# A change to a kernel

A Trainium2 kernel in Tile. Each change is traced through the code before it is run; then its result is given, and at the end why.

## The inputs

From the reference program:

~~~python
D_MODEL = 1024
BATCH = 1
SEQ = 1024
DEPTH = 1
HEAD_DIM = 64
NSA_HEADS = 8
NSA_KV_GROUPS = 2
NSA_WIDTH = NSA_HEADS * HEAD_DIM
CMP_STRIDE = 16
CMP_BLOCK = 2 * CMP_STRIDE
CMP_HIDDEN = 128
SLC_BLOCK = 64
SLC_TOPN = 16
NSA_WINDOW = 512
SLC_QUERY_BLOCK = 64
SWA_HEADS = 4
SWA_KV_HEADS = 2
SWA_WIDTH = SWA_HEADS * HEAD_DIM
SWA_WINDOW = 128
RWKV_HEADS = 4
RWKV_WIDTH = RWKV_HEADS * HEAD_DIM
DECAY_LORA = 64
ICLR_LORA = 64
VRES_LORA = 32
RWKV_SHIFT_WIDTH = 3 * RWKV_WIDTH + DECAY_LORA + ICLR_LORA
N_BRANCHES = 3
QUERY_BLOCK = 128
NORM_EPS = 1e-6
GN_EPS = 64e-5
NEG_INF = -1e30
FORCE = 1e9
F32 = jnp.float32
N_IN = sum(size for _, size in IN_SEGMENTS)
kernel_name = "hybrid_nsa_swa_rwkv7_gated_parallel"
_first_inputs = setup_inputs
_narrow_inputs = setup_inputs
~~~

The reference program's inputs, by name, type and shape:

~~~text
x: float32 [1, 1024, 1024]
norm_g: float32 [1, 1024]
w_in: float32 [1, 1024, 6808]
b_merge: float32 [1, 3, 1024]
cmp_pe_k: float32 [1, 32, 64]
cmp_w1_k: float32 [1, 2048, 128]
cmp_w2_k: float32 [1, 128, 64]
cmp_pe_v: float32 [1, 32, 64]
cmp_w1_v: float32 [1, 2048, 128]
cmp_w2_v: float32 [1, 128, 64]
swa_sinks: float32 [1, 4]
rwkv_mu: float32 [1, 896]
rwkv_w0: float32 [1, 256]
rwkv_w2: float32 [1, 64, 256]
rwkv_a0: float32 [1, 256]
rwkv_a2: float32 [1, 64, 256]
rwkv_k_k: float32 [1, 256]
rwkv_k_a: float32 [1, 256]
rwkv_r_k: float32 [1, 4, 64]
rwkv_ln_w: float32 [1, 256]
rwkv_ln_b: float32 [1, 256]
rwkv_v0: float32 [0, 256]
rwkv_v1: float32 [0, 256, 32]
rwkv_v2: float32 [0, 32, 256]
proj_a: float32 [1, 512, 1024]
proj_b: float32 [1, 256, 1024]
proj_c: float32 [1, 256, 1024]
w_out: float32 [1, 1024, 1024]
final_g: float32 [1024]
~~~

## The kernel

This version passes the check below. Parts that the changes do not touch are left out, as marked.

~~~python
import math
from contextlib import ExitStack
import concourse.bass as bass
import concourse.tile as tile
from concourse import mybir
from concourse._compat import with_exitstack
from concourse.masks import make_identity
F32 = mybir.dt.float32
F32R = mybir.dt.float32r
BF16 = mybir.dt.bfloat16
AF = mybir.ActivationFunctionType
OP = mybir.AluOpType
AX = mybir.AxisListType
PSUM = bass.MemoryType.PSUM
P = 128
T = 1024
D = 1024
KT = D // P
NH = 512
NB = T // P
CH = 64
NCH = T // CH
HB = CH // 2
G_LORA = (5200, 7440)
G_KK = (3870, 9360)
G_GM = (1390, 840)
G_BK = (600, 600)
G_UV = (190, 280)
G_INV = (15000, 16500)
G_P1 = (1680, 2800)
G_CH = (640, 1040)
G_GN = (2500, 3250)
G_V, G_CM = 5600, 2880
G_Q, G_SCORE, G_OWN, G_FIRST, G_LAST = (1510, 90, 1110), (500, 950, 950), 390, (780, 1390, 1330), (480, 1140, 700)
TB, LATE = 6, 4
CP = 1
WR, WB = 512, 2
G_0, WP, PSP = 0, 1, 0
START = "x:0 wa:0-2 x:1 wa:2-8 k0:0-2 x:2 k0:2-8 x:3 z6 x:4 x:5 x:6 x:7"
SE = 0
RQ = 512
ORDER = (0, 1, 2, 3, 4, 5, 6, 7)
PB, NMB, LAG = 6, 4, 6
NEG = -1e30
LINE = 64
NORM_EPS = 1e-6
GN_EPS = 64e-5
DEC = math.exp(-0.5)
OFF = dict(a_q=0, kv_cmp=512, kv_slc=768, kv_win=1024, gate=1280, a_z=1304, b_q=1816,
           b_kv=2072, b_z=2328, c_shift=2584, c_z=3480, merge=3736)
W_TILES, W_COLS = {}, []
def _tile(name, *ranges):
    W_TILES[name] = len(W_COLS)
    W_COLS.append(ranges)
_tile("wa", (OFF["c_shift"] + 768, 128))
for _p in range(2):
    for _i, _n in enumerate("rkv"):
# ... lines 58 to 76 left out
V_COLS = [(OFF["kv_slc"] + 128, 64), (OFF["kv_win"] + 128, 64),
          (OFF["kv_slc"] + 192, 64), (OFF["kv_win"] + 192, 64),
          (OFF["b_kv"] + 128, 128), (OFF["gate"], 24)]
NV = sum(n for _, n in V_COLS)
VSET = {("slc", 0): 0, ("win", 0): 1, ("slc", 1): 2, ("win", 1): 3, ("b", 0): 4, ("b", 1): 5}
VEC = dict(norm_g=0, b_merge=8, mu_wa=32, mu_r=33, mu_k=35, mu_v=37, w0=39, a0=41, k_k=43,
           k_a=45, r_k=47, ln_w=49, ln_b=51)
NVEC = 53
class Stream:
    def __init__(self):
        self.tasks = []
        self.open = False
        self.due = 0.0
    def add(self, *gens):
        self.tasks += gens
    def run(self, ns):
        self.due += ns
        while self.due > 0 and self.tasks:
            self.open = True
            try:
                self.due -= next(self.tasks[0])
            except StopIteration:
                self.tasks.pop(0)
                self.open = False
    def first(self, *gens):
        i = int(self.open)
        self.tasks[i:i] = gens
    def need(self, *gens):
        while any(g in self.tasks for g in gens):
            dense(self.tasks.pop(0))
            self.open = False
    def finish(self):
        if self.open:
            dense(self.tasks.pop(0))
            self.open = False
    def drain(self):
        self.run(1e12)
def dense(gen):
    for _ in gen:
        pass
def lined(pool, cols, **kw):
    n = LINE // 4
    return pool.tile([P, (cols + n - 1) // n * n], F32, **kw)[:, 0:cols]
@with_exitstack
def trunk(ctx, tc, a, out):
    nc = tc.nc
    pe, act, dve, pool = nc.tensor, nc.scalar, nc.vector, nc.gpsimd
    cst = ctx.enter_context(tc.tile_pool(name="cst", bufs=1))
    edge = ctx.enter_context(tc.tile_pool(name="edge", bufs=1, side="right"))
    rowok = edge.tile([P, 8], F32, name="rowok")[:, 0:1]
    xh_stack = ctx.enter_context(ExitStack())
    xhp = xh_stack.enter_context(tc.tile_pool(name="xh", bufs=1, side="right"))
    wst = ctx.enter_context(tc.tile_pool(name="wst", bufs=2))
    pj_stack = ctx.enter_context(ExitStack())
    gst = pj_stack.enter_context(tc.tile_pool(name="gst", bufs=2))
    pj = pj_stack.enter_context(tc.tile_pool(name="pj", bufs=2, space=PSUM))
    vec = lined(cst, NVEC, name="vec")
    nc.scalar.dma_start(vec, a["vec"])
    eps = lined(cst, 2, name="eps")
    dve.memset(eps[:, 0:1], NORM_EPS)
    dve.memset(eps[:, 1:2], GN_EPS)
    def col(name, i=0, t=vec):
        return t[:, VEC[name] + i:VEC[name] + i + 1]
    def split_w(src, n):
        hi, lo = wst.tile([P, n], F32R, name="wh"), wst.tile([P, n], F32R, name="wl")
        if not isinstance(src, list):
            src = [src[:, i:i + WR] for i in range(0, n, WR)]
        c1 = 0
        for piece in src:
            c = slice(c1, c1 + piece.shape[-1])
            c1 = c.stop
            load_w(wst.tile([P, WR], F32, name="wr", bufs=WB)[:, 0:piece.shape[-1]], piece, hi[:, c], lo[:, c])
        return hi, lo
    def load_w(raw, src, hi, lo):
        nc.sync.dma_start(raw, src)
        act.activation(hi, raw, AF.Copy)
        weng[0].tensor_sub(lo, raw, hi.bitcast(F32))
    weng = [dve]
    x_hi = xhp.tile([P, KT, T], F32R, name="x_hi")
    x_lo = xhp.tile([P, KT, T], F32R, name="x_lo")
    ident = cst.tile([P, P], F32, name="ident")
    make_identity(nc, ident)
    def mm3(ps, lhs, rhs, n):
        cost = max(107.0, ps.shape[-1] / 2.4)
        for k in range(n):
            lh, ll = lhs(k)
            rh, rl = rhs(k)
            pe.matmul(ps, lh, rh, start=k == 0, stop=False)
            yield cost
            pe.matmul(ps, lh, rl, start=False, stop=False)
            yield cost
            pe.matmul(ps, ll, rh, start=False, stop=k == n - 1)
            yield cost
    def weights(name):
        return [w.rearrange("p (k n) -> p k n", k=KT) for w in split_w(a["w"][W_TILES[name]], KT * P)]
    def product(hi, lo, ts, ps):
        return mm3(ps, lambda k: (hi[:, k], lo[:, k]), lambda k: (x_hi[:, k, ts], x_lo[:, k, ts]), KT)
    def project(name, evac, w=None):
        hi, lo = w or weights(name)
        for h in range(2):
            ts = slice(h * NH, (h + 1) * NH)
            ps = pj.tile([P, NH], F32, name="pj")
            yield from product(hi, lo, ts, ps)
            evac(h, ts, ps)
    y_scr = tc.dram_tile([2, P, T], F32, name="y_scr")
    o_scr = tc.dram_tile([3, 4, 64, T], F32, name="o_scr")
    z_scr = tc.dram_tile([8, P, T], F32, name="z_scr")
    g_scr = [[tc.dram_tile([2, P, T], F32, name=f"g_scr{b}{m}") for m in range(4)] for b in range(3)]
    def zgate(i):
        def evac(h, ts, ps):
            t = gst.tile([P, NH], F32, name="gs")
            act.activation(t, ps, AF.Tanh, scale=0.5)
            dve.scalar_tensor_tensor(t, t, 1.0, ps, op0=OP.add, op1=OP.mult)
            nc.sync.dma_start(z_scr[i, :, ts], t)
        return f"z{i}", evac
    def mgate(br, m):
        def evac(h, ts, ps):
            t = gst.tile([P, NH], F32, name="gs")
            act.activation(t, ps, AF.Tanh, bias=col("b_merge", 8 * br + m, hvec), scale=0.5)
            nc.sync.dma_start(g_scr[br][m // 2][m % 2, :, ts], t)
        return f"m{br}{m}", evac
    fill = Stream()
    hvec = lined(cst, NVEC, name="hvec")
    dve.tensor_scalar(hvec, vec, 0.5, None, op0=OP.mult)
    first = {}
    pj0_stack = ExitStack()
    pj0 = pj0_stack.enter_context(tc.tile_pool(name="pj0", bufs=1, space=PSUM))
    with tc.tile_pool(name="x0", bufs=1) as x0, tc.tile_pool(name="x0p", bufs=1, space=PSUM) as x0p:
        names, xrs = ("wa", "k0"), []
        ws = {n: [x0.tile([P, KT * P], F32R, name=f"w{i}{n}") for i in range(2)] for n in names}
        act.activation(lined(x0, 1, name="warm"), eps[:, 0:1], AF.Sqrt)
        for step in START.split():
            what, *c = step.split(":")
            if what == "x":
                xrs.append(x0.tile([P, D], F32, name="xr", bufs=6))
                nc.sync.dma_start(xrs[-1], a["x"][len(xrs) * P - P:len(xrs) * P])
            elif what in names:
                c0, c1 = [int(i) for i in c[0].split("-")]
                c = slice(c0 * P, c1 * P)
                load_w(x0.tile([P, (c1 - c0) * P], F32, name=f"raw{step}"), a["w"][W_TILES[what]][:, c], ws[what][0][:, c], ws[what][1][:, c])
            else:
                w6 = weights(what)
        for n in names:
            for h in range(2):
                first[n, h] = pj0.tile([P, NH], F32, name=f"p{n}{h}")
        def normalised(i):
            ts = slice(2 * i * P, 2 * i * P + 2 * P)
            for xr in xrs[2 * i:2 * i + 2]:
                ss = lined(x0, 2, name="ss", bufs=4)
                act.activation(x0.tile([P, D], F32, name="sq", bufs=2), xr, AF.Square, accum_out=ss[:, 0:1])
                act.activation(ss[:, 1:2], ss[:, 0:1], AF.Sqrt, bias=eps[:, 0:1], scale=1.0 / D)
                dve.reciprocal(ss[:, 1:2], ss[:, 1:2])
                dve.tensor_scalar(xr, xr, ss[:, 1:2], None, op0=OP.mult)
            for k2 in range(0, KT, 2):
                tr = x0p.tile([P, 2, 2, P], F32, name="tr", bufs=2)
                for j in range(2):
                    for b in range(2):
                        pe.transpose(tr[:, j, b], xrs[2 * i + b][:, (k2 + j) * P:(k2 + j + 1) * P], ident)
                for j in range(2):
                    k, t = k2 + j, tr[:, j].rearrange("p b t -> p (b t)")
                    act.activation(x_hi[:, k, ts], t, AF.Copy, scale=col("norm_g", k))
                    dve.scalar_tensor_tensor(x_lo[:, k, ts], t, col("norm_g", k), x_hi[:, k, ts].bitcast(F32),
                                             op0=OP.mult, op1=OP.subtract)
        def begun(i):
            h, o = divmod(i, 2)
            ts = slice(2 * i * P, 2 * i * P + 2 * P)
            for k in range(KT):
                for n in names:
                    ps = first[n, h][:, 2 * o * P:2 * o * P + 2 * P]
                    hi, lo = [w[:, k * P:(k + 1) * P] for w in ws[n]]
                    pe.matmul(ps, hi, x_hi[:, k, ts], start=k == 0, stop=False, skip_group_check=True)
                    pe.matmul(ps, lo, x_hi[:, k, ts], start=False, stop=False, skip_group_check=True)
                    pe.matmul(ps, hi, x_lo[:, k, ts], start=False, stop=k == KT - 1, skip_group_check=True)
        fill.add(project(*zgate(6), w6))
        normalised(0)
        for i in range(4):
# ... lines 253 to 255 left out
            if i == 1:
                fill.run(5000)
    identb = cst.tile([P, P], BF16, name="identb")
    pool.tensor_copy(identb, ident)
    blk1 = cst.tile([P, P], F32R, name="blk1")
    with tc.tile_pool(name="blk", bufs=1) as bp:
        blk0 = bp.tile([P, P], F32, name="blk0")
        pool.memset(blk0, 0.0)
        pool.memset(blk0[0:64, 0:64], 1.0)
        pool.memset(blk0[64:128, 64:128], 1.0)
        pool.tensor_copy(blk1, blk0)
    caus = cst.tile([P, P], BF16, name="caus")
    pool.memset(caus, 0.0)
    pool.affine_select(caus, caus, pattern=[[-1, P]], compare_op=OP.is_ge, fill=NEG, base=0,
                       channel_multiplier=1)
    cmpm = cst.tile([P, NB, 64], BF16, name="cmpm")
# ... lines 272 to 274 left out
    seen = cst.tile([P, P], F32, name="seen")
# ... lines 276 to 279 left out
    pool.affine_select(rowok, rowok, pattern=[[0, 1]], compare_op=OP.is_ge, fill=0.0, base=-31,
                       channel_multiplier=1)
    fill.add(*[project(*zgate(i)) for i in (7, 4, 5, 0, 1, 2, 3)])
    fill.add(*[project(*mgate(b, m)) for b in (2, 0, 1) for m in range(8)])
    rwkv(tc, a, first, pj0_stack, ident, blk1, vec, hvec, eps, col, project, fill, y_scr, z_scr)
    weng[0] = (dve, pool)[WP]
    attention(tc, a, gst, ident, identb, caus, seen, cmpm, rowok, project, mm3, x_hi, x_lo, fill, o_scr)
    fill.drain()
    weng[0] = dve
    pj_stack.close()
    xh_stack.close()
    finish(tc, a, out, eps, split_w, mm3, wst, y_scr, o_scr, z_scr, g_scr)
def rwkv(tc, a, first, pj0_stack, ident, blk1, vec, hvec, eps, col, project, fill, y_scr, z_scr):
    nc = tc.nc
    pe, act, dve, pool = nc.tensor, nc.scalar, nc.vector, nc.gpsimd
    with ExitStack() as st:
        big = st.enter_context(tc.tile_pool(name="rk", bufs=1))
        tmp = st.enter_context(tc.tile_pool(name="rkt", bufs=1))
        def t4(name):
            return tmp.tile([P, T], F32R if name in ("hi", "lo") else F32, name=name, tag="t4", bufs=9)
        def head_sums(ps, hi, lo):
            pe.matmul(ps, blk1, hi, start=True, stop=False)
            pe.matmul(ps, blk1, lo, start=False, stop=True)
        def lower(i, lo, x, hi):
            (dve, pool)[SE >> i & 1].tensor_sub(lo, x, hi.bitcast(F32))
        gmask = big.tile([P, 2, CH], F32, name="gmask")
        pool.memset(gmask, 1.0)
# ... lines 307 to 310 left out
        keep = big.tile([P, NCH, CH], BF16, name="keep")
        pool.memset(keep, 1.0)
        pool.memset(keep[:, :, 0:1], 0.0)
        wa2 = big.tile([P, 256], F32, name="wa2")
        nc.scalar.dma_start(wa2, a["wa2"])
        def shifted(name, mu, out_tile):
            z = lined(tmp, T + 1, name="z")
            pool.memset(z[:, 0:1], 0.0)
            def evac(h, ts, ps):
                act.activation(z[:, 1 + h * NH:1 + (h + 1) * NH], ps, AF.Copy)
            if (name, 0) in first:
                for h in range(2):
                    evac(h, slice(h * NH, (h + 1) * NH), first[name, h])
            else:
                fill.finish()
                dense(project(name, evac))
            d = t4("d")
            pool.tensor_sub(d, z[:, 0:T], z[:, 1:T + 1])
            dve.scalar_tensor_tensor(out_tile, d, mu, z[:, 1:T + 1], op0=OP.mult, op1=OP.add)
        wa = big.tile([P, T], F32, name="wa")
        shifted("wa", col("mu_wa"), wa)
        act.activation(wa[0:64], wa[0:64], AF.Tanh)
        xk0 = t4("xk")
        shifted("k0", col("mu_k", 0), xk0)
        pj0_stack.close()
        ps_g = st.enter_context(tc.tile_pool(name="rkg", bufs=4, space=PSUM))
        ps_c = st.enter_context(tc.tile_pool(name="rkc", bufs=1, space=PSUM))
        fill.run(G_0)
        for p in range(2):
            if p == 0:
                xk = xk0
            else:
                xk = t4("xk")
                shifted(f"k{p}", col("mu_k", p), xk)
            slw, ai = t4("lora"), t4("lora")
            psl = [[ps_g.tile([P, NH], F32, name="g") for h in range(2)] for j in range(2)]
            for h in range(2):
                for j in range(2):
                    rs = slice(64 * j, 64 * j + 64)
                    pe.matmul(psl[j][h], wa2[rs, p * P:(p + 1) * P], wa[rs, h * NH:(h + 1) * NH], start=True, stop=True)
            for j, (o, b) in enumerate(((slw, "w0"), (ai, "a0"))):
                for h in range(2):
                    act.activation(o[:, h * NH:(h + 1) * NH], psl[j][h], AF.Tanh, bias=col(b, p, hvec), scale=0.5)
            dve.tensor_scalar(slw, slw, 0.5 * DEC, 0.5 * DEC, op0=OP.mult, op1=OP.add)
            cl = t4("cl")
            dve.tensor_tensor_scan(cl, keep.rearrange("p c t -> p (c t)"), slw, 0.0, op0=OP.mult, op1=OP.add)
            dprev = slw
            pool.tensor_sub(dprev, cl, slw)
            act.activation(dprev, dprev, AF.Exp, scale=-1.0)
            dcum = t4("dcum")
            act.activation(dcum, cl, AF.Exp, scale=-1.0)
            act.activation(cl, cl, AF.Exp)
            dinv = cl
            fill.run(G_LORA[p])
            dve.tensor_scalar(ai, ai, 0.5, 0.5, op0=OP.mult, op1=OP.add)
            AR = big.tile([P, NCH, 2, CH], F32, name="AR")
            BK = big.tile([P, NCH, 2, CH], F32, name="BK")
            def c3(t):
                return t.rearrange("p (c t) -> p c t", t=CH)
            kk = t4("kk")
            dve.tensor_scalar(kk, xk, col("k_k", p), None, op0=OP.mult)
            sq = t4("sq")
            act.activation(sq, kk, AF.Square)
            sqh = t4("hi")
            for h in range(2):
                ts = slice(h * NH, (h + 1) * NH)
                act.activation(sqh[:, 0:NH], sq[:, ts], AF.Copy)
                lower(0, sqh[:, NH:], sq[:, ts], sqh[:, 0:NH])
                fill.run(G_KK[p] // 2)
                ps = ps_g.tile([P, NH], F32, name="g")
                head_sums(ps, sqh[:, 0:NH], sqh[:, NH:])
                act.activation(sq[:, ts], ps, AF.Sqrt)
            dve.tensor_scalar(sq, sq, 1e-12, None, op0=OP.max)
            for i in range(0, T, RQ):
                dve.reciprocal(sq[:, i:i + RQ], sq[:, i:i + RQ])
            dve.tensor_mul(kk, kk, sq)
            dve.tensor_mul(AR[:, :, 0], c3(kk), c3(dprev))
            dve.scalar_tensor_tensor(kk, kk, -1.0, ai, op0=OP.mult, op1=OP.mult)
            dve.tensor_mul(BK[:, :, 0], c3(kk), c3(dinv))
            dve.tensor_scalar(ai, ai, -1.0, col("k_a", p), op0=OP.add, op1=OP.mult)
            dve.scalar_tensor_tensor(xk, ai, 1.0, xk, op0=OP.add, op1=OP.mult)
            dve.tensor_mul(BK[:, :, 1], c3(xk), c3(dinv))
            dchunk = big.tile([P, NCH], F32, name="dchunk")
            dve.tensor_copy(dchunk, c3(dcum)[:, :, CH - 1])
            xr = t4("xr")
            shifted(f"r{p}", col("mu_r", p), xr)
            dve.tensor_mul(AR[:, :, 1], c3(xr), c3(dcum))
            dve.scalar_tensor_tensor(xr, xr, col("r_k", p), xk, op0=OP.mult, op1=OP.mult)
            xrl, xrh = t4("lo"), t4("hi")
            act.activation(xrh, xr, AF.Copy)
            lower(1, xrl, xr, xrh)
            xv = tmp.tile([P, CH + T], F32, name="xv")
            pool.memset(xv[:, 0:CH], 0.0)
            shifted(f"v{p}", col("mu_v", p), xv[:, CH:])
            GM = big.tile([P, NCH, 2, 2, CH], F32, name="GM")
            for c0 in range(0, NCH, 4):
                psm = [ps_g.tile([P, 4, P], F32, name="g") for _ in range(2)]
                for c in range(4):
                    for h in range(2):
                        hs = slice(64 * h, 64 * h + 64)
                        pe.matmul(psm[h][:, c], BK[hs, c0 + c].rearrange("p j t -> p (j t)"),
                                  AR[hs, c0 + c].rearrange("p j t -> p (j t)"), start=True, stop=True)
                for h in range(2):
                    dve.tensor_tensor(GM[:, c0:c0 + 4, h].rearrange("p c j t -> p c (j t)"), psm[h],
                                      gmask.rearrange("p j t -> p (j t)").unsqueeze(1).to_broadcast([P, 4, P]),
                                      op=OP.mult)
                fill.run(G_GM[p])
            scr = tc.dram_tile([2, NCH, 2, HB, HB], F32, name=f"scr{p}")
            scr2 = tc.dram_tile([2, 2, NCH, 2, HB, HB], F32, name=f"scr2{p}")
            for b in range(2):
                nc.sync.dma_start(scr[b].rearrange("c h s t -> s (c h) t"),
                                  GM[b * HB:(b + 1) * HB, :, :, 0, b * HB:(b + 1) * HB].rearrange(
                                      "s c h t -> s (c h) t"))
            bonus = t4("bonus")
            for h in range(2):
                ts = slice(h * NH, (h + 1) * NH)
                ps = ps_g.tile([P, NH], F32, name="g")
                head_sums(ps, xrh[:, ts], xrl[:, ts])
                dve.tensor_mul(bonus[:, ts], ps, xv[:, CH + h * NH:CH + (h + 1) * NH])
            UV = big.tile([P, NCH, 2, 64], F32, name="UV")
            for c0 in range(0, NCH, 4):
                ps = ps_g.tile([P, 4, P], F32, name="g")
                for c in range(4):
                    pe.transpose(ps[:, c], xv[:, (c0 + c) * CH:(c0 + c) * CH + P], ident)
                act.activation(UV[64:128, c0:c0 + 4].rearrange("p c h v -> p c (h v)"), ps[64:128], AF.Copy)
                fill.run(G_UV[p])
            At = big.tile([CH, NCH, 2, 64], F32, name="At")
            for c8 in range(0, NCH, 8):
                ps = ps_g.tile([P, 8, 64], F32, name="g")
# ... lines 440 to 445 left out
                for c0 in range(c8, c8 + 8, 4):
                    ps = ps_g.tile([P, 4, P], F32, name="g")
                    for c in range(4):
                        pe.transpose(ps[0:CH, c], AR[:, c0 + c, 0], ident)
                    act.activation(At[:, c0:c0 + 4].rearrange("p c h k -> p c (h k)"), ps[0:CH], AF.Copy)
                fill.run(2 * G_UV[p])
            BKt = big.tile([P, NCH, P], F32, name="BKt")
            for c0 in range(0, NCH, 4):
                bs = t4("bs")[:, 0:8 * CH].rearrange("p (c t) -> p c t", c=4)
                dve.tensor_mul(bs, BK[:, c0:c0 + 4].rearrange("p c j t -> p c (j t)"),
                               dchunk[:, c0:c0 + 4].unsqueeze(2).to_broadcast([P, 4, 2 * CH]))
                fill.run(G_BK[p])
                ps = ps_g.tile([P, 4, P], F32, name="g")
                for c in range(4):
                    pe.transpose(ps[:, c], bs[:, c], ident)
                act.activation(BKt[:, c0:c0 + 4], ps, AF.Copy)
            IV = big.tile([P, NCH, 2, CH], F32, name="IV", tag="BK")
            IV = IV.rearrange("p c j t -> p (c j t)")
            AI = IV[0:64, 0:HB * HB].rearrange("p (s t) -> p s t", t=HB)
            TI = IV[0:64, HB * HB:].rearrange("p (s t) -> p s t", t=HB)
# ... lines 466 to 479 left out
            TT = big.tile([CH, 2 * NCH, CH], F32, name="TT")
# ... lines 481 to 486 left out
            for q in range(2):
                ps = ps_g.tile([P, NCH, HB], F32, name="g")
# ... lines 489 to 492 left out
                ps = ps_g.tile([P, NCH, HB], F32, name="g")
# ... lines 494 to 498 left out
            TA = big.tile([CH, NCH, 2, 64], F32, name="TA", tag="BK")
            TAT = t4("TAT").rearrange("p (c t) -> p c t", t=CH)
            TB = t4("TB").rearrange("p (c t) -> p c t", t=CH)
            S = t4("S").rearrange("p (c v) -> p c v", v=64)
            pss = []
            for c8 in range(0, NCH, 8):
                psN = ps_c.tile([P, 8, 64], F32, name="psN", bufs=2)
                pss.append(psN)
                psT = ps_g.tile([P, 8, CH], F32, name="g")
# ... lines 508 to 511 left out
                for c0 in range(c8, c8 + 8, 4):
                    psA = ps_g.tile([P, 4, 2, 64], F32, name="g")
                    psU = ps_g.tile([P, 4, 2, 64], F32, name="g")
# ... lines 515 to 520 left out
                    act.activation(UV[0:64, c0:c0 + 4], psU[CH:P], AF.Copy)
                    fill.run(G_BK[p])
                psB = ps_g.tile([P, 8, 64], F32, name="g")
                for c in range(c8, c8 + 8):
# ... lines 525 to 528 left out
                for c in range(c8, c8 + 8):
                    for h in range(2):
                        hs = slice(64 * h, 64 * h + 64)
                        pe.matmul(psN[hs, c - c8], BKt[:, c, hs], UV[:, c, h], start=c == c8, stop=False,
                                  skip_group_check=True)
                fill.run(G_BK[p])
            pool.memset(S[:, 0], 0.0)
            Sb = big.tile([P, NCH, 2, 64], F32, name="Sb", tag="At")
            pool.memset(Sb[0:64, :, 1], 0.0)
            pool.memset(Sb[64:128, :, 0], 0.0)
            for c in range(NCH - 1):
                ps = pss[c // 8][:, c % 8]
                if c > 0:
                    for h in range(2):
                        hs = slice(64 * h, 64 * h + 64)
                        pe.matmul(ps[hs], TB[hs, c], S[hs, c], start=False, stop=True, skip_group_check=True)
                dve.scalar_tensor_tensor(S[:, c + 1], S[:, c], dchunk[:, c:c + 1], ps, op0=OP.mult, op1=OP.add)
                fill.run(G_CH[p])
            y = t4("y")
            z = t4("oz")
            nc.sync.dma_start(z, z_scr[6 + p])
            for c8 in range(0, NCH, 8):
                for h in range(2):
                    hs = slice(64 * h, 64 * h + 64)
                    act.activation(Sb[hs, c8:c8 + 8, h], S[hs, c8:c8 + 8], AF.Copy)
                ps = ps_g.tile([P, 4, P], F32, name="g")
# ... lines 555 to 558 left out
                for j in range(2):
                    u = UV[0:64, c8 + j:c8 + 8:2].rearrange("p c h v -> p c (h v)")
                    dve.tensor_add(u, u, ps[64 * j:64 * j + 64])
                fill.run(G_CH[p])
                psy = ps_g.tile([P, 8, CH], F32, name="g")
                for c in range(c8, c8 + 8):
                    for h in range(2):
                        hs = slice(64 * h, 64 * h + 64)
                        pe.matmul(psy[hs, c - c8], UV[:, c, h], GM[:, c, h, 1], start=True, stop=False)
                        pe.matmul(psy[hs, c - c8], Sb[:, c, h], AR[:, c, 1], start=False, stop=True)
                act.activation(y[:, c8 * CH:(c8 + 8) * CH], psy.rearrange("p c t -> p (c t)"), AF.Copy)
                fill.run(G_CH[p])
            for h in range(2):
                ts = slice(h * NH, (h + 1) * NH)
                ps = ps_g.tile([P, NH], F32, name="g")
                ys = t4("hi")
                act.activation(ys[:, NH:], y[:, ts], AF.Copy)
                lower(2, ys[:, 0:NH], y[:, ts], ys[:, NH:])
                head_sums(ps, ys[:, NH:], ys[:, 0:NH])
                dve.scalar_tensor_tensor(y[:, ts], ps, -1.0 / 64, y[:, ts], op0=OP.mult, op1=OP.add)
                ys, sq2 = t4("hi"), t4("sq")[:, 0:NH]
                act.activation(sq2, y[:, ts], AF.Square)
                act.activation(ys[:, NH:], sq2, AF.Copy)
                lower(3, ys[:, 0:NH], sq2, ys[:, NH:])
                fill.run(G_GN[p])
                ps = ps_g.tile([P, NH], F32, name="g")
                head_sums(ps, ys[:, NH:], ys[:, 0:NH])
                act.activation(sq2, ps, AF.Sqrt, bias=eps[:, 1:2], scale=1.0 / 64)
                for i in range(0, NH, min(NH, RQ)):
                    dve.reciprocal(sq2[:, i:i + RQ], sq2[:, i:i + RQ])
                dve.scalar_tensor_tensor(y[:, ts], y[:, ts], col("ln_w", p), sq2, op0=OP.mult, op1=OP.mult)
                dve.scalar_tensor_tensor(y[:, ts], y[:, ts], col("ln_b", p), bonus[:, ts], op0=OP.add, op1=OP.add)
                pool.tensor_mul(y[:, ts], y[:, ts], z[:, ts])
            nc.sync.dma_start(y_scr[p], y)
def attention(tc, a, gst, ident, identb, caus, seen, cmpm, rowok, project, mm3, x_hi, x_lo, fill, o_scr):
    nc = tc.nc
    pe, act, dve, pool = nc.tensor, nc.scalar, nc.vector, nc.gpsimd
    with ExitStack() as st:
        qk = st.enter_context(tc.tile_pool(name="qk", bufs=1))
        kv = st.enter_context(tc.tile_pool(name="kv", bufs=1))
        def queries(name):
            q = [qk.tile([P, T], F32R, name="q", bufs=4) for _ in range(2)]
            def evac(h, ts, ps):
                for i in range(2):
                    own, oth = slice(64 * i, 64 * i + 64), slice(64 - 64 * i, 128 - 64 * i)
                    act.activation(q[i][own, ts], ps[own], AF.Copy, scale=0.125)
                    dve.scalar_tensor_tensor(q[i][oth, ts], ps[own], 0.125, q[i][own, ts].bitcast(F32), op0=OP.mult,
                                             op1=OP.subtract)
            return q, project(name, evac)
        def keys(name):
            k = [[qk.tile([P, T], F32R, name="k", bufs=4) for _ in range(2)] for _ in range(2)]
            def evac(h, ts, ps):
                t = gst.tile([P, NH], F32, name="gs")
                act.activation(t, ps, AF.Copy)
                for i in range(2):
                    own, oth = slice(64 * i, 64 * i + 64), slice(64 - 64 * i, 128 - 64 * i)
                    act.activation(k[i][0][own, ts], t[own], AF.Copy)
                    act.activation(k[i][0][oth, ts], t[own], AF.Copy)
                    for o in (own, oth):
                        dve.tensor_sub(k[i][1][o, ts], t[own], k[i][0][own, ts].bitcast(F32))
            return k, project(name, evac)
        def qkeys(kname, *qnames):
            k, *gens = keys(kname)
            q = []
            for n in qnames:
                t, gen = queries(n)
                q += t
                gens.append(gen)
            fill.first(*gens)
            return k, q, gens
        V = kv.tile([P, NB, 6, 2, 64], F32R, name="V")
        gate = kv.tile([P, NB, 24], F32, name="gate")
        with tc.tile_pool(name="wv", bufs=1, side="right") as wvp, \
                tc.tile_pool(name="pjv", bufs=2, space=PSUM) as pjv:
            raw = wvp.tile([P, KT, NV], F32, name="raw")
            hi, lo = [wvp.tile([P, KT, (NV + 15) // 16 * 16], F32R, name=n)[:, :, 0:NV] for n in ("hi", "lo")]
            for k2 in range(0, KT, 2):
                ks = slice(k2, k2 + 2)
                nc.sync.dma_start(raw[:, ks], a["wv"][:, ks])
                act.activation(hi[:, ks], raw[:, ks], AF.Copy)
                dve.tensor_sub(lo[:, ks], raw[:, ks], hi[:, ks].bitcast(F32))
            kb, qb, gens = qkeys("kb", "qb0", "qb1")
            fill.run(G_V)
            for b in range(NB):
                bs = slice(b * P, (b + 1) * P)
                ps = pjv.tile([P, NH], F32, name="pjv")
                dense(mm3(ps[:, 0:NV], lambda k: (x_hi[:, k, bs], x_lo[:, k, bs]), lambda k: (hi[:, k], lo[:, k]), KT))
                pv = ps[:, 0:384].rearrange("p (s d) -> p s d", d=64)
                act.activation(V[:, b, :, 0], pv, AF.Copy)
# ... lines 648 to 650 left out
        ps_s = st.enter_context(tc.tile_pool(name="ps_s", bufs=3, space=PSUM))
        ps_o = st.enter_context(tc.tile_pool(name="ps_o", bufs=1, space=PSUM))
        kcc = kv.tile([P, 2, 2, 64], F32R, name="kcc")
        vcc = kv.tile([P, 2, 2, 64], F32R, name="vcc")
        with tc.tile_pool(name="cm", bufs=1, side="right") as cm:
            x2s = []
            for name, i in (("kc", 0), ("vc", 1)):
                x2 = cm.tile([P, 2, T + 32], F32, name="x2", bufs=2)
# ... lines 659 to 661 left out
                pec = cm.tile([P, 16], F32, name="pec", bufs=2)
                nc.sync.dma_start(pec, a["pe"][i])
                dve.tensor_copy(x2[:, 0, T:T + 32:2], pec)
                def evac(h, ts, ps):
                    for g in range(2):
                        hs = slice(64 * g, 64 * g + 64)
                        dve.tensor_copy(x2[0:64, g, ts], ps[hs])
                        u = slice(max(1, h * NH), (h + 1) * NH)
                        act.activation(x2[64:128, g, u.start - 1:u.stop - 1], x2[0:64, g, u], AF.Copy)
# ... lines 671 to 673 left out
            for i in range(2):
                w1 = cm.tile([P, 16, P], F32, name="w1", bufs=2)
                nc.sync.dma_start(w1, a["w1"][i])
                w2 = cm.tile([P, 64], F32, name="w2", bufs=2)
                nc.sync.dma_start(w2, a["w2"][i])
                ph = ps_o.tile([P, 2, 65], F32, name="tr", bufs=2)
# ... lines 680 to 684 left out
                th = cm.tile([P, 2, 64], F32, name="cth")
                act.activation(th, ph[:, :, 0:64], AF.Tanh, bias=bias[:, 1:2], scale=0.5)
                hb = cm.tile([P, 2, 64], F32, name="hb")
# ... lines 688 to 690 left out
                po = ps_o.tile([P, 2, 64], F32, name="pv")
                if i == 0:
                    w2d = cm.tile([P, 2, 64], F32, name="w2d")
# ... lines 694 to 699 left out
                else:
                    hd = cm.tile([P, 2, 2, 64], F32, name="hd")
# ... lines 702 to 709 left out
        wk = st.enter_context(tc.tile_pool(name="wk", bufs=2))
        def mask(ps, m):
            pe.matmul(ps, identb, m, start=False, stop=True, skip_group_check=True)
        def emit(pv, i, qs):
            o = wk.tile([P, 4, P], F32, name="o")
            dve.tensor_copy(o, pv)
            ol = wk.tile([64, 4, P], F32, name="ol")
            act.activation(ol, o[64:128], AF.Copy)
            dve.tensor_add(ol, ol, o[0:64])
            nc.sync.dma_start(o_scr[i, :, :, qs].rearrange("h d q -> d h q"), ol)
        late = []
        def flush(n):
            while len(late) > n:
                late.pop(0)()
        def products(pv, v, th, tl, start=False, stop=False):
            pe.matmul(pv, v.rearrange("p j d -> p (j d)"), th, start=start, stop=False, skip_group_check=True)
            pe.matmul(pv, v.rearrange("p j d -> p (j d)"), tl, start=False, stop=stop, skip_group_check=True)
        def transposes(p4, both, prods):
            tr = ps_o.tile([P, 4, P], F32, name="tr", bufs=2)
            for h in range(4):
                pe.transpose(tr[:, h], p4[h], ident)
            th = wk.tile([P, 4, P], F32R, name="th", bufs=TB)
            act.activation(th, tr, AF.Copy)
            tl = wk.tile([P, 4, P], F32R, name="tl", bufs=TB)
# ... lines 734 to 738 left out
            for t, name in ((th, "th"), (tl, "tl")):
                f = wk.tile([P, 4, P], F32R, name=name, bufs=TB)
# ... lines 741 to 748 left out
        def swa_unit(b, kb, qb):
# ... lines 750 to 753 left out
            nm = wk.tile([P, 4, 4], F32, name="nm", bufs=NMB)
            p4 = wk.tile([P, 4, P], F32, name="p", bufs=PB)
            def score(u):
                us = slice(2 * u, 2 * u + 2)
                ps = ps_s.tile([P, 2, nk, P], F32, name="s")
# ... lines 759 to 780 left out
            def block():
                def prods(*parts):
                    pv = ps_o.tile([P, 4, P], F32, name="pv")
                    for j in range(nk):
                        th, tl = parts[2 * j:2 * j + 2]
                        for g in range(2):
                            gs = slice(2 * g, 2 * g + 2)
                            products(pv[:, gs], V[:, b - j, 4 + g], th[:, gs], tl[:, gs], start=j == 0 and g == 0,
                                     stop=j == nk - 1)
                    emit(pv, 2, qs)
                transposes([p4[:, h] for h in range(4)], nk == 2, prods)
# ... lines 792 to 794 left out
        def cmp_unit(g, b, q, pv):
            un = Unit()
            qs = slice(b * P, (b + 1) * P)
            nm = wk.tile([P, 4, 4], F32, name="nm", bufs=NMB)
            p4 = wk.tile([P, 4, 64], F32, name="p", bufs=PB)
            def score():
                ps = ps_s.tile([P, 4, 2, 64], F32, name="s")
# ... lines 802 to 814 left out
            def block():
                tr = ps_o.tile([P, 2, P], F32, name="tr", bufs=2)
                for i in range(2):
                    pe.transpose(tr[:, i], p4[:, 2 * i:2 * i + 2].rearrange("p j n -> p (j n)"), ident)
                t = wk.tile([P, 2, 2, P], F32R, name="th", bufs=TB)
# ... lines 820 to 823 left out
                def prods():
                    pe.matmul(pv[0], vcc[:, g].rearrange("p j d -> p (j d)"), t.rearrange("p i j q -> p (i j) q"),
                              start=False, stop=True, skip_group_check=True)
                    emit(pv[0], g, qs)
# ... lines 828 to 831 left out
        def nsa_unit(g, b, br, ks, q, pv):
# ... lines 833 to 839 left out
            nm = wk.tile([P, 2, 4, 4], F32, name="nm", bufs=NMB)
            ps_of = {}
            own = []
            def weights(h, c):
                t, i = ps_of[h, c]
                return t[:, i]
            def score_own():
                ps = ps_s.tile([P, 4, P], F32, name="s")
                for h in range(4):
                    for j in range(2):
                        pe.matmul(ps[:, h], q[h][:, qs], ks[j][:, qs], start=h == 0 and j == 0, stop=h == 3 and j == 1,
                                  skip_group_check=True)
                own.append(wk.tile([P, 4, P], F32, name="p", bufs=PB))
                act.activation(own[0], ps, AF.Copy)
            def score(c, h0, nh):
                n = min(NH, w - c * NH)
                hs = slice(h0, h0 + nh)
                if h0 % 2 == 0:
                    p = wk.tile([P, max(nh, 2), n], F32, name="p", bufs=PB)
                    for i in range(max(nh, 2)):
                        ps_of[h0 + i, c] = p, i
                ps = ps_s.tile([P, nh, n], F32, name="s")
# ... lines 862 to 875 left out
                if c == nchunk - 1 and h0 + nh == 4:
                    scale()
            def scale():
                gt = gate[:, b, 8 * br + 4 * g:8 * br + 4 * g + 4]
                if nchunk == 2:
# ... lines 881 to 898 left out
            def block(kb_):
                both = wrap and kb_ == 0
                def prods(th, tl, *far):
                    if br == 1 and kb_ == 0:
                        pv.append(ps_o.tile([P, 4, P], F32, name="pv"))
                    s = VSET["slc" if br == 1 else "win", g]
                    products(pv[0], V[:, b if both else k0 + kb_, s], th, tl, start=br == 1 and kb_ == 0)
                    if both:
                        products(pv[0], V[:, k0, s], *far)
                c, o = divmod(kb_ * P, NH)
                transposes([weights(h, c)[:, o:o + P] for h in range(4)], both, prods)
# ... lines 910 to 953 left out
def finish(tc, a, out, eps, split_w, mm3, wst, y_scr, o_scr, z_scr, g_scr):
    nc = tc.nc
    pe, act, dve, pool = nc.tensor, nc.scalar, nc.vector, nc.gpsimd
    KB = ((0, 4), (4, 2), (6, 2))
    GF, GL = (6, 7), {(2, 0): (4,), (2, 2): (5,), (2, 4): (0,), (2, 6): (1,), (1, 0): (2,), (1, 2): (3,)}
    HB_, GB, YB, TT_, OB = 5, 4, 14, 3, 1
    WO = {(1, 2): (4,), (1, 6): (5,), (0, 0): (6, 7), (0, 2): (0, 1), (0, 4): (2, 3)}
    with ExitStack() as st:
        wo = st.enter_context(tc.tile_pool(name="wo", bufs=1, side="right"))
        mxp = st.enter_context(tc.tile_pool(name="mx", bufs=1, side="right"))
        mixed = mxp.tile([P, KT, T], F32, name="mixed")
        fgp = st.enter_context(tc.tile_pool(name="fgp", bufs=1))
        fg = fgp.tile([P, D], F32, name="fg")
        po = st.enter_context(tc.tile_pool(name="op", bufs=4, space=PSUM))
        hp = st.enter_context(tc.tile_pool(name="hp", bufs=2))
        wk = yp = st.enter_context(tc.tile_pool(name="yy", bufs=YB))
        def parts(names, shape, first):
            return [(hp if first else yp).tile(shape, F32R, name=n, tag="ya" if first else "yy") for n in names]
        with tc.tile_pool(name="pp", bufs=4, space=PSUM) as pp:
            def gated(i):
                y_hi, y_lo = parts(("y_hi", "y_lo"), [P, T], i == GF[0])
                y = hp.tile([P, T], F32, name="y", tag="h", bufs=HB_)
# ... lines 976 to 978 left out
                else:
                    z = hp.tile([P, T], F32, name="z", tag="h", bufs=HB_)
# ... lines 981 to 992 left out
            for br in (2, 1, 0):
                i0, n = KB[br]
                for m2 in range(0, 8, 2):
# ... lines 996 to 998 left out
                    gs = [wk.tile([P, 2, NH], F32, name="g", tag="g", bufs=GB) for _ in range(2)]
# ... lines 1000 to 1003 left out
                    for k in WO.get((br, m2), ()):
                        if k < 4:
                            o_hi[k], o_lo[k] = parts(("o_hi", "o_lo"), [P, D], k == 0)
                        else:
                            o_hi[k], o_lo[k] = [wo.tile([P, D], F32R, name=n, tag=f"wo{k}", bufs=2) for n in ("o_hi", "o_lo")]
                        raw = hp.tile([P, D], F32, name="wor", tag="wor", bufs=OB)
# ... lines 1010 to 1015 left out
                    for m, h in (0, 0), (1, 0), (0, 1), (1, 1):
                        ts = slice(h * NH, (h + 1) * NH)
                        ps = pp.tile([P, NH], F32, name="pp")
# ... lines 1019 to 1023 left out
                        else:
                            t = wk.tile([P, NH], F32, name="t", tag="t", bufs=TT_)
# ... lines 1026 to 1029 left out
        for b in range(NB):
            bs = slice(b * P, (b + 1) * P)
            x = hp.tile([P, D], F32, name="x", tag="h", bufs=HB_)
            nc.sync.dma_start(x, a["x"][bs])
            sq = wk.tile([P, D], F32, name="sq", tag="g", bufs=GB)
            ss = wk.tile([P, 4], F32, name="ss", bufs=2)
            mh, ml = [yp.tile([P, KT, P], F32R, name=n, tag="yy") for n in ("mh", "ml")]
# ... lines 1037 to 1041 left out
            for i, (n0, n1) in enumerate(zip(cuts, cuts[1:])):
                ns = slice(n0, n1)
                ps = po.tile([P, NH], F32, name="op")[:, 0:n1 - n0]
# ... lines 1045 to 1059 left out
    tiles = np.stack([np.concatenate([w[:, c:c + n] for c, n in r], axis=1) for r in W_COLS])
# ... lines 1061 to 1067 left out
    mu = i["rwkv_mu"][0]
# ... lines 1069 to 1082 left out
def kernel(**inputs):
# ... lines 1084 to 1088 left out
    aps = {k: nc.dram_tensor(k, v.shape, mybir.dt.from_np(v.dtype), kind="ExternalInput").ap()
           for k, v in arrays.items()}
    out = nc.dram_tensor("out", (T, D), F32, kind="ExternalOutput").ap()
# ... lines 1092 to 1096 left out
~~~

## The check

Each version is built for the chip and then run in the instruction-level simulator with its race detector on. The run must end, and the outputs must be finite and agree with the reference within bounds. A version can fail by a data race, a semaphore race, a deadlock, NaN or inf, wrong values, a read of memory that it has not written, or a refusal by the build. The simulator fills memory that was never written with NaN and refuses most reads of bytes that still belong to an earlier tile. Tile gives a tile its slot at its first write; tiles of one tag take their slots in the order in which the code first writes them, while other ready work may be reordered; a deadlock over slots is found when the kernel is built.

## Change 1, to the kernel above

~~~diff
--- before.py
+++ after.py
@@ -21,8 +21,8 @@
 CH = 64
 NCH = T // CH
 HB = CH // 2
-G_LORA = (5200, 7440)
-G_KK = (3870, 9360)
+G_LORA = (2400, 2400)
+G_KK = (1000, 1500)
 G_GM = (1390, 840)
 G_BK = (600, 600)
 G_UV = (190, 280)
@@ -30,7 +30,7 @@
 G_P1 = (1680, 2800)
 G_CH = (640, 1040)
 G_GN = (2500, 3250)
-G_V, G_CM = 5600, 2880
+G_V, G_CM = 13000, 2880
 G_Q, G_SCORE, G_OWN, G_FIRST, G_LAST = (1510, 90, 1110), (500, 950, 950), 390, (780, 1390, 1330), (480, 1140, 700)
 TB, LATE = 6, 4
 CP = 1
@@ -198,6 +198,8 @@
     fill = Stream()
     hvec = lined(cst, NVEC, name="hvec")
     dve.tensor_scalar(hvec, vec, 0.5, None, op0=OP.mult)
+    ovec = lined(cst, NVEC, name="ovec")
+    dve.tensor_scalar(ovec, vec, -1.0, 1.0, op0=OP.mult, op1=OP.add)
     first = {}
     pj0_stack = ExitStack()
     pj0 = pj0_stack.enter_context(tc.tile_pool(name="pj0", bufs=1, space=PSUM))
@@ -281,7 +283,7 @@
                        channel_multiplier=1)
     fill.add(*[project(*zgate(i)) for i in (7, 4, 5, 0, 1, 2, 3)])
     fill.add(*[project(*mgate(b, m)) for b in (2, 0, 1) for m in range(8)])
-    rwkv(tc, a, first, pj0_stack, ident, blk1, vec, hvec, eps, col, project, fill, y_scr, z_scr)
+    rwkv(tc, a, first, pj0_stack, ident, blk1, vec, hvec, ovec, eps, col, project, fill, y_scr, z_scr)
     weng[0] = (dve, pool)[WP]
     attention(tc, a, gst, ident, identb, caus, seen, cmpm, rowok, project, mm3, x_hi, x_lo, fill, o_scr)
     fill.drain()
@@ -289,7 +291,7 @@
     pj_stack.close()
     xh_stack.close()
     finish(tc, a, out, eps, split_w, mm3, wst, y_scr, o_scr, z_scr, g_scr)
-def rwkv(tc, a, first, pj0_stack, ident, blk1, vec, hvec, eps, col, project, fill, y_scr, z_scr):
+def rwkv(tc, a, first, pj0_stack, ident, blk1, vec, hvec, ovec, eps, col, project, fill, y_scr, z_scr):
     nc = tc.nc
     pe, act, dve, pool = nc.tensor, nc.scalar, nc.vector, nc.gpsimd
     with ExitStack() as st:
@@ -317,31 +319,45 @@
             z = lined(tmp, T + 1, name="z")
             pool.memset(z[:, 0:1], 0.0)
             def evac(h, ts, ps):
-                act.activation(z[:, 1 + h * NH:1 + (h + 1) * NH], ps, AF.Copy)
+                act.activation(z[:, 1 + h * NH:1 + (h + 1) * NH], ps, AF.Copy, scale=col(*mu))
+                dve.scalar_tensor_tensor(out_tile[:, ts], ps, col(*mu, ovec), z[:, ts], op0=OP.mult, op1=OP.add)
             if (name, 0) in first:
                 for h in range(2):
                     evac(h, slice(h * NH, (h + 1) * NH), first[name, h])
             else:
                 fill.finish()
                 dense(project(name, evac))
-            d = t4("d")
-            pool.tensor_sub(d, z[:, 0:T], z[:, 1:T + 1])
-            dve.scalar_tensor_tensor(out_tile, d, mu, z[:, 1:T + 1], op0=OP.mult, op1=OP.add)
         wa = big.tile([P, T], F32, name="wa")
-        shifted("wa", col("mu_wa"), wa)
+        shifted("wa", ("mu_wa", 0), wa)
         act.activation(wa[0:64], wa[0:64], AF.Tanh)
         xk0 = t4("xk")
-        shifted("k0", col("mu_k", 0), xk0)
+        shifted("k0", ("mu_k", 0), xk0)
         pj0_stack.close()
         ps_g = st.enter_context(tc.tile_pool(name="rkg", bufs=4, space=PSUM))
         ps_c = st.enter_context(tc.tile_pool(name="rkc", bufs=1, space=PSUM))
+        def keys(p, xk):
+            kk, sq = t4("kk"), t4("sq")
+            hl = t4("hi")
+            for h in range(2):
+                ts = slice(h * NH, (h + 1) * NH)
+                dve.tensor_scalar(kk[:, ts], xk[:, ts], col("k_k", p), None, op0=OP.mult)
+                act.activation(sq[:, ts], kk[:, ts], AF.Square)
+                act.activation(hl[:, 0:NH], sq[:, ts], AF.Copy)
+                lower(0, hl[:, NH:], sq[:, ts], hl[:, 0:NH])
+                ps = ps_g.tile([P, NH], F32, name="g")
+                head_sums(ps, hl[:, 0:NH], hl[:, NH:])
+                act.activation(sq[:, ts], ps, AF.Sqrt)
+                fill.run(G_KK[p])
+            for i in range(0, T, RQ):
+                ts = slice(i, i + RQ)
+                dve.tensor_scalar(sq[:, ts], sq[:, ts], 1e-12, None, op0=OP.max)
+                dve.reciprocal(sq[:, ts], sq[:, ts])
+                dve.tensor_mul(kk[:, ts], kk[:, ts], sq[:, ts])
+            return xk, kk
         fill.run(G_0)
         for p in range(2):
             if p == 0:
-                xk = xk0
-            else:
-                xk = t4("xk")
-                shifted(f"k{p}", col("mu_k", p), xk)
+                xk, kk = keys(0, xk0)
             slw, ai = t4("lora"), t4("lora")
             psl = [[ps_g.tile([P, NH], F32, name="g") for h in range(2)] for j in range(2)]
             for h in range(2):
@@ -354,46 +370,26 @@
             dve.tensor_scalar(slw, slw, 0.5 * DEC, 0.5 * DEC, op0=OP.mult, op1=OP.add)
             cl = t4("cl")
             dve.tensor_tensor_scan(cl, keep.rearrange("p c t -> p (c t)"), slw, 0.0, op0=OP.mult, op1=OP.add)
-            dprev = slw
-            pool.tensor_sub(dprev, cl, slw)
-            act.activation(dprev, dprev, AF.Exp, scale=-1.0)
             dcum = t4("dcum")
             act.activation(dcum, cl, AF.Exp, scale=-1.0)
             act.activation(cl, cl, AF.Exp)
             dinv = cl
             fill.run(G_LORA[p])
-            dve.tensor_scalar(ai, ai, 0.5, 0.5, op0=OP.mult, op1=OP.add)
             AR = big.tile([P, NCH, 2, CH], F32, name="AR")
             BK = big.tile([P, NCH, 2, CH], F32, name="BK")
             def c3(t):
                 return t.rearrange("p (c t) -> p c t", t=CH)
-            kk = t4("kk")
-            dve.tensor_scalar(kk, xk, col("k_k", p), None, op0=OP.mult)
-            sq = t4("sq")
-            act.activation(sq, kk, AF.Square)
-            sqh = t4("hi")
-            for h in range(2):
-                ts = slice(h * NH, (h + 1) * NH)
-                act.activation(sqh[:, 0:NH], sq[:, ts], AF.Copy)
-                lower(0, sqh[:, NH:], sq[:, ts], sqh[:, 0:NH])
-                fill.run(G_KK[p] // 2)
-                ps = ps_g.tile([P, NH], F32, name="g")
-                head_sums(ps, sqh[:, 0:NH], sqh[:, NH:])
-                act.activation(sq[:, ts], ps, AF.Sqrt)
-            dve.tensor_scalar(sq, sq, 1e-12, None, op0=OP.max)
-            for i in range(0, T, RQ):
-                dve.reciprocal(sq[:, i:i + RQ], sq[:, i:i + RQ])
-            dve.tensor_mul(kk, kk, sq)
-            dve.tensor_mul(AR[:, :, 0], c3(kk), c3(dprev))
-            dve.scalar_tensor_tensor(kk, kk, -1.0, ai, op0=OP.mult, op1=OP.mult)
-            dve.tensor_mul(BK[:, :, 0], c3(kk), c3(dinv))
-            dve.tensor_scalar(ai, ai, -1.0, col("k_a", p), op0=OP.add, op1=OP.mult)
+            dve.tensor_mul(AR[:, :, 0, 1:], c3(kk)[:, :, 1:], c3(dcum)[:, :, 0:CH - 1])
+            dve.tensor_copy(AR[:, :, 0, 0], c3(kk)[:, :, 0])
+            dve.scalar_tensor_tensor(kk, ai, 1.0, kk, op0=OP.add, op1=OP.mult)
+            dve.scalar_tensor_tensor(BK[:, :, 0], c3(kk), -0.5, c3(dinv), op0=OP.mult, op1=OP.mult)
+            dve.tensor_scalar(ai, ai, -1.0, col("k_a", p, hvec), op0=OP.add, op1=OP.mult)
             dve.scalar_tensor_tensor(xk, ai, 1.0, xk, op0=OP.add, op1=OP.mult)
             dve.tensor_mul(BK[:, :, 1], c3(xk), c3(dinv))
             dchunk = big.tile([P, NCH], F32, name="dchunk")
             dve.tensor_copy(dchunk, c3(dcum)[:, :, CH - 1])
             xr = t4("xr")
-            shifted(f"r{p}", col("mu_r", p), xr)
+            shifted(f"r{p}", ("mu_r", p), xr)
             dve.tensor_mul(AR[:, :, 1], c3(xr), c3(dcum))
             dve.scalar_tensor_tensor(xr, xr, col("r_k", p), xk, op0=OP.mult, op1=OP.mult)
             xrl, xrh = t4("lo"), t4("hi")
@@ -401,7 +397,7 @@
             lower(1, xrl, xr, xrh)
             xv = tmp.tile([P, CH + T], F32, name="xv")
             pool.memset(xv[:, 0:CH], 0.0)
-            shifted(f"v{p}", col("mu_v", p), xv[:, CH:])
+            shifted(f"v{p}", ("mu_v", p), xv[:, CH:])
             GM = big.tile([P, NCH, 2, 2, CH], F32, name="GM")
             for c0 in range(0, NCH, 4):
                 psm = [ps_g.tile([P, 4, P], F32, name="g") for _ in range(2)]
@@ -568,6 +564,10 @@
                         pe.matmul(psy[hs, c - c8], Sb[:, c, h], AR[:, c, 1], start=False, stop=True)
                 act.activation(y[:, c8 * CH:(c8 + 8) * CH], psy.rearrange("p c t -> p (c t)"), AF.Copy)
                 fill.run(G_CH[p])
+            if p == 0:
+                xk = t4("xk")
+                shifted("k1", ("mu_k", 1), xk)
+                later = keys(1, xk)
             for h in range(2):
                 ts = slice(h * NH, (h + 1) * NH)
                 ps = ps_g.tile([P, NH], F32, name="g")
@@ -590,6 +590,8 @@
                 dve.scalar_tensor_tensor(y[:, ts], y[:, ts], col("ln_b", p), bonus[:, ts], op0=OP.add, op1=OP.add)
                 pool.tensor_mul(y[:, ts], y[:, ts], z[:, ts])
             nc.sync.dma_start(y_scr[p], y)
+            if p == 0:
+                xk, kk = later
 def attention(tc, a, gst, ident, identb, caus, seen, cmpm, rowok, project, mm3, x_hi, x_lo, fill, o_scr):
     nc = tc.nc
     pe, act, dve, pool = nc.tensor, nc.scalar, nc.vector, nc.gpsimd
~~~

### Trace

**Step 1. Inventory of the diff.**
- Constants: `G_LORA`, `G_KK` shrink and `G_V` grows. They alter only where `fill` work is issued.
- `ovec`: new `cst` tile, 256 bytes, holding 1 - vec.
- `rwkv` call and signature gain `ovec`.
- `shifted`: `evac` scales into `z` (tag `z`, one slot) and writes `out_tile` from PSUM; tile `d` (tag `t4`) and the Pool subtract go; `mu` becomes a tuple.
- `keys(p, xk)`: new helper, with `kk`, `sq`, `hi` from `t4` and one `g` bank per half.
- Loop head: keys for p=0 are computed first; `shifted` for k1 goes.
- `dprev` removed; AR and BK formulas rewritten; `ai` rescale removed.
- r and v calls take tuples.
- After the psy loop at p=0: `shifted("k1")` and `keys(1, xk)`; at the body's end `xk, kk = later`.

**Step 2. Does `ovec` hold what `col` reads?** `dve.tensor_scalar(ovec, vec, -1.0, 1.0, mult, add)` gives 1 - vec over 53 columns, written before `rwkv`. `col(*mu, ovec)` binds `("mu_k", 1)` to name and i, and `ovec` to t. Columns 32 to 38 are in range, and each [P,1] slice is a legal pointer scalar.

**Step 3. New `shifted`.** For h=0 ScalarE writes z[1..512] = mu*ps and Pool writes z[0] = 0. DVE then reads z[0:512] and ps[0:512]. For h=1 ScalarE writes z[513..1024] and DVE reads z[512:1024]; element 512 came from h=0. The result is (1-mu)*cur + mu*prev, equal to the old mu*(prev-cur)+cur. The read of z[0] follows `pool.memset(z[:, 0:1], 0.0)`, which Tile orders across engines. DVE has one PSUM input (ps) and one SBUF tensor, within the limit the Trainium skill's PSUM page sets.

**Step 4. Bank collision between the two readers of ps?** ScalarE and DVE both read one bank, and the PSUM page says even two reads collide. DVE also reads the z that this ScalarE instruction writes, so a true dependency puts it after completion. For `first[n, h]` the halves are separate one-bank tiles. No overlap is possible within a bank.

**Step 5. `z` has one slot.** The k1 call's memset needs v0's z released. Its last reader is the h=1 `scalar_tensor_tensor` into xv, which does not depend on k1. The chain ends.

**Step 6. Decay algebra.** `keep` is zero at each chunk start, so cl restarts there and old dprev at t=0 was exp(0)=1. For t≥1, cl-slw is cl[t-1], so dprev[t]=dcum[t-1]. New code writes `AR[:, :, 0, 1:]` as [P,16,63] from kk[1:] and dcum[0:63], and `AR[:, :, 0, 0]` from kk[0]. Elements 0 and 1 to 63 cover the chunk exactly, with matching shapes.

**Step 7. The iclr algebra.** ai now stays tanh. Old BK0 = -kk*(0.5*tanh+0.5)*dinv; new is (tanh+1)*kk, times -0.5, times dinv. Old k factor was (0.5*tanh-0.5)*k_a; new is (tanh-1)*(0.5*k_a) through `hvec`. Both agree. AR reads kk before kk is overwritten, and both are on DVE under Tile's tracking.

**Step 8. `keys`.** Square, split, head sums, Sqrt, max, reciprocal and multiply run per half; `RQ` is 512, so i takes 0 and 512, covering T. `t4("hi")` gives F32R; hl[:,0:512] and hl[:,512:1024] are written before `head_sums`. At h=1 overwriting waits for h=0's matmuls. The matmul operands match the removed code's.

**Step 9. Can nine `t4` slots deadlock?** p=0 start: xk, kk, sq, hi = 4. After sq and hi go: xk, kk, slw, ai, cl, dcum = 6. Later xr, lo, hi with xk and dcum draining: 5. At the new call, bonus, y and oz are live; S's last printed reader is the Sb copy for c8=8, and TB's is the c=14 recurrence matmul, both earlier. Adding xk, kk, sq, hi gives 7. In the norm loop, bonus, y, oz, xk, kk plus hi, hi, sq gives 8. At p=1 xk and kk persist with slw, ai, cl, dcum: 6, plus a draining y. Every tenth claim waits on an earlier tile whose readers need no later tile. Lines 466 to 479, 508 to 511, 515 to 520 and 525 to 528 are left out and may take slots; xk and kk of p=1 are not live there during p=0, and p=1 no longer needs them at that point.

**Step 10. PSUM.** `keys` runs after `pj0_stack.close()` and after `ps_g` opens, its definition too. Banks: pj 2 + rkg 4 + rkc 2 = 8, unchanged. In `keys(1)` each g tile is freed by its Sqrt; psy is freed by the y copy.

**Step 11. Is `z_scr[6+p]` still written before its load is traced?** One projection costs 48*213 = about 10240 ns of fill. Before p=0's load the printed runs give 2000+2400+5560+760+760+2400+3600+9600, about 27000, and z6 is at the head with 5000 already run. z7 is next and is complete long before p=1's load. The smaller budgets do not strand either. `fill.drain()` still precedes `finish`.

**Step 12. `G_V` = 13000.** This is a budget of about 1.3 projections of `fill`. Slots `k` and `q` (four each) hold just kb, qb0, qb1 then, and `gens` exist before the run.

**Step 13. Names.** `shifted("k1")` reassigns xk at p=0 after its last printed use there. The helper's z is local, so outer z (oz) survives for `pool.tensor_mul`. `later` is bound at p=0 and unpacked before p=1.

**Step 14. SBUF bytes in rwkv.** Printed cst: 3648+256 = 3904; edge 32; x_hi and x_lo 65536; wst 20480; gst 4096. rk: 512+2048+1024+4096+8192+8192+64+16384+8192*4 = 73280. rkt: 36864+4160+4352 = 45376. The sum is 212704 against about 208 KiB (about 212,800), so about 100 remain. Tiles on unseen lines cannot be judged.

**Step 15. SBUF in attention.** Printed: 94048 for outer pools, 32768 qk, 24576+768+2048 kv, and about 57856 in wk (o, ol, th, tl, p, nm), near 212064. That leaves about 750 bytes, with unit bodies left out. Growth is 256 bytes; the printed total fits.

**Step 16. Weighing.** No printed line shows a fault. The riskiest new access is DVE's read of `z[:, ts]` beside ps. It is closed by the `act.activation` into z on the line before, by the memset of z[0], and by Tile's dependency on both. The forecast is a pass, with residual doubt on SBUF space, where an unseen small tile could tip the build into refusal.

Verdict before the run: it passes the check (chance of passing: 80 in 100).

### Result

The version passed the check.

## Why change 1 passed

A near version deadlocked:

~~~text
DeadlockException: Deadlock detected!
Tile z_2254 (needed by I-2255, InstMemset from kernel.py::320) is waiting for a slot of tag 'z' (without tag= or offset=, a tile's tag is its name) of pool 'rkt' (bufs=1); all of that tag's slots are held by z_2137.
Tile hi_1966 (needed by I-1969, InstActivation from kernel.py::581) is waiting for a slot of tag 't4' of pool 'rkt' (bufs=9); all of that tag's slots are held by bonus_969, hi_1949, hi_1950, kk_1947, oz_1728, sq_1948, sq_1967, xk_1836, y_1727.
[cut]
~~~

From that version to this one (the hunks that bear on the fault; one other is left out):

~~~diff
--- before.py
+++ after.py
@@ -338,15 +338,25 @@
         def keys(p, xk):
             kk, sq = t4("kk"), t4("sq")
-            hl = [t4("hi") for _ in range(2)]
+            hl = t4("hi")
             for h in range(2):
                 ts = slice(h * NH, (h + 1) * NH)
                 dve.tensor_scalar(kk[:, ts], xk[:, ts], col("k_k", p), None, op0=OP.mult)
                 act.activation(sq[:, ts], kk[:, ts], AF.Square)
-                act.activation(hl[h][:, 0:NH], sq[:, ts], AF.Copy)
-                lower(0, hl[h][:, NH:], sq[:, ts], hl[h][:, 0:NH])
-            return xk, kk, sq, hl
+                act.activation(hl[:, 0:NH], sq[:, ts], AF.Copy)
+                lower(0, hl[:, NH:], sq[:, ts], hl[:, 0:NH])
+                ps = ps_g.tile([P, NH], F32, name="g")
+                head_sums(ps, hl[:, 0:NH], hl[:, NH:])
+                act.activation(sq[:, ts], ps, AF.Sqrt)
+                fill.run(G_KK[p])
+            for i in range(0, T, RQ):
+                ts = slice(i, i + RQ)
+                dve.tensor_scalar(sq[:, ts], sq[:, ts], 1e-12, None, op0=OP.max)
+                dve.reciprocal(sq[:, ts], sq[:, ts])
+                dve.tensor_mul(kk[:, ts], kk[:, ts], sq[:, ts])
+            return xk, kk
         fill.run(G_0)
-        xk, kk, sq, hl = keys(0, xk0)
         for p in range(2):
+            if p == 0:
+                xk, kk = keys(0, xk0)
             slw, ai = t4("lora"), t4("lora")
             psl = [[ps_g.tile([P, NH], F32, name="g") for h in range(2)] for j in range(2)]
@@ -358,10 +368,4 @@
                 for h in range(2):
                     act.activation(o[:, h * NH:(h + 1) * NH], psl[j][h], AF.Tanh, bias=col(b, p, hvec), scale=0.5)
-            for h in range(2):
-                ts = slice(h * NH, (h + 1) * NH)
-                fill.run(G_LORA[p] // 2)
-                ps = ps_g.tile([P, NH], F32, name="g")
-                head_sums(ps, hl[h][:, 0:NH], hl[h][:, NH:])
-                act.activation(sq[:, ts], ps, AF.Sqrt)
             dve.tensor_scalar(slw, slw, 0.5 * DEC, 0.5 * DEC, op0=OP.mult, op1=OP.add)
             cl = t4("cl")
@@ -371,13 +375,9 @@
             act.activation(cl, cl, AF.Exp)
             dinv = cl
+            fill.run(G_LORA[p])
             AR = big.tile([P, NCH, 2, CH], F32, name="AR")
             BK = big.tile([P, NCH, 2, CH], F32, name="BK")
             def c3(t):
                 return t.rearrange("p (c t) -> p c t", t=CH)
-            dve.tensor_scalar(sq, sq, 1e-12, None, op0=OP.max)
-            for i in range(0, T, RQ):
-                dve.reciprocal(sq[:, i:i + RQ], sq[:, i:i + RQ])
-            fill.run(G_KK[p])
-            dve.tensor_mul(kk, kk, sq)
             dve.tensor_mul(AR[:, :, 0, 1:], c3(kk)[:, :, 1:], c3(dcum)[:, :, 0:CH - 1])
             dve.tensor_copy(AR[:, :, 0, 0], c3(kk)[:, :, 0])
@@ -592,5 +592,5 @@
             nc.sync.dma_start(y_scr[p], y)
             if p == 0:
-                xk, kk, sq, hl = later
+                xk, kk = later
 def attention(tc, a, gst, ident, identb, caus, seen, cmpm, rowok, project, mm3, x_hi, x_lo, fill, o_scr):
     nc = tc.nc
~~~

The tightest place is the tail of p=0, where `keys(1, xk)` runs before the norm loop. `t4` has `bufs=9`. There `bonus`, `y`, `oz`, `xk` and `kk` stay live. One half of the norm loop adds at most two `hi` and one `sq`, making 8.

This holds because `keys` now finishes with its own temporaries. `head_sums(ps, hl[:, 0:NH], hl[:, NH:])` is the last reader of `hl`, `dve.tensor_mul(kk[:, ts], kk[:, ts], sq[:, ts])` is the last reader of `sq`, and only `return xk, kk` crosses into p=1.

The near version returned `xk, kk, sq, hl` with two `hi` tiles. Its message lists the nine holders: those five, `sq_1948`, `hi_1949`, `hi_1950`, and the norm loop's own `sq_1967`. `hi_1966` had no slot. Those held `hi` tiles and `sq_1948` had their last readers only in p=1, after the lora stage. The circle closes through tag order: the deferred `head_sums` of p=1 writes a `g` tile that comes after the norm loop's second `g` tile in the code, and that tile's first write reads `hi_1966`. The `psl` tiles of p=1 come after it too, and they are drained by writes into `slw` and `ai`, which need `t4` slots after `hi_1966`. The wait of `z_2254` is likely a consequence.

The rule comes from the stated slot behaviour (first write, tag order) and the message.

On a chip. No chip run of this version is shown, and a pass in the simulator leaves that open.

The trace in hindsight. Step 9 decided it: its 7 at the call and 8 in the norm loop recount correctly against nine slots. Its phrase "Every tenth claim waits on an earlier tile whose readers need no later tile" was asserted, not traced claim by claim, and it rested partly on left-out lines. Recounted: fill 27080, rwkv SBUF 212704 with about 100 left, attention 212064 on the printed lines. The pass settles the open space doubts in steps 14 and 15, and whether unseen `t4` claims tip step 9 over nine.

To carry over. When a helper is moved ahead of a stage that shares its tile tag, count every tile it returns or leaves unread until later against that tag's slots, together with the stage's own temporaries, and check whether the releasing readers themselves wait on that tag or on a full PSUM pool.
